# A change to a kernel

A Trainium2 kernel in raw Bass. Each change is traced through the code before it is run; then its result is given, and at the end why.

## The inputs

From the reference program:

~~~python
D_MODEL = 2048
BATCH = 1
SEQ = 256
DEPTH = 2
CHUNK = 64
N_MEM = 256
HEAD_DIM = 64
A_HEADS = 16
A_LEFT_CHUNKS = 8
A_BAND = (A_LEFT_CHUNKS + 1) * CHUNK
REL_CLIP = 128
B_HEADS = 16
B_KV_HEADS = 2
B_GROUP = B_HEADS // B_KV_HEADS
B_WINDOW = 128
B_LEFT_CHUNKS = B_WINDOW // CHUNK - 1
ROPE_THETA = 10000.0
A_W = A_HEADS * HEAD_DIM
B_QW = B_HEADS * HEAD_DIM
B_KW = B_KV_HEADS * HEAD_DIM
ATT_IN = 3 * A_W + B_QW + 2 * B_KW
ATT_OUT = A_W + B_QW
D_RNN = D_MODEL
RNN_BLOCKS = 16
RNN_BLOCK_W = D_RNN // RNN_BLOCKS
RNN_CONV = 4
LRU_C = 8.0
XA_HEADS = 4
XA_HEAD_DIM = 128
XA_W = XA_HEADS * XA_HEAD_DIM
D_FF = 5632
FFN_CONV = 3
EPS = 1e-6
N_ATT = (DEPTH + 1) // 2
N_REC = DEPTH // 2
kernel_name = "hybrid_chunked_relpos_swa_sink_rglru_convffn"
~~~

The reference program's inputs, by name, type and shape:

~~~text
x: float32 [1, 256, 2048]
mem: float32 [1, 256, 2048]
att_norm: float32 [1, 2048]
att_w_in: float32 [1, 2048, 4352]
att_a_qnorm: float32 [1, 64]
att_a_knorm: float32 [1, 64]
att_a_relbias: float32 [1, 16, 257]
att_b_qnorm: float32 [1, 64]
att_b_knorm: float32 [1, 64]
att_b_sinks: float32 [1, 16]
att_w_out: float32 [1, 2048, 2048]
rec_norm: float32 [1, 2048]
rec_w_in: float32 [1, 2048, 4096]
rec_conv_w: float32 [1, 4, 2048]
rec_conv_b: float32 [1, 2048]
rec_gate_a_w: float32 [1, 16, 128, 128]
rec_gate_a_b: float32 [1, 2048]
rec_gate_x_w: float32 [1, 16, 128, 128]
rec_gate_x_b: float32 [1, 2048]
rec_lambda: float32 [1, 2048]
rec_w_out: float32 [1, 2048, 2048]
mem_norm: float32 [2048]
xa_norm: float32 [2, 2048]
xa_wq: float32 [2, 2048, 512]
xa_wkv: float32 [2, 2048, 1024]
xa_qnorm: float32 [2, 128]
xa_knorm: float32 [2, 128]
xa_wo: float32 [2, 512, 2048]
ffn_norm: float32 [2, 2048]
ffn_w_up: float32 [2, 2048, 11264]
ffn_conv_w: float32 [2, 3, 11264]
ffn_conv_b: float32 [2, 11264]
ffn_w_down: float32 [2, 5632, 2048]
~~~

## The kernel

This version passes the check below. Parts that the changes do not touch are left out, as marked.

~~~python
import concourse.bass as bass
from concourse import mybir
from contextlib import ExitStack
import numpy as np
P = 128
D_MODEL, SEQ, N_MEM = 2048, 256, 256
KT = D_MODEL // P
TT = SEQ // P
CHUNK, HEAD_DIM = 64, 64
A_HEADS, B_HEADS, B_KV_HEADS, REL_CLIP = 16, 16, 2, 128
XA_HEADS, XA_DIM = 4, 128
XA_W = XA_HEADS * XA_DIM
A_W = A_HEADS * HEAD_DIM
D_FF = 5632
FT = D_FF // P
# ... lines 16 to 18 left out
SLOTS = 4
UE = 1024
COLS = 512
NEG = -1e30
SQ = 32
TOK_DOWN = FT // 2
X_TURNS = {8: (0, 0), 9: (0, 1), 10: (1, 0), 11: (1, 1)}
U_FULL = KT // 2
# ... lines 27 to 41 left out
HALO, RUN = 4, 4 + CHUNK
UP_ITER = FT // 4
MOVES = 16 * 16
FIRST_UNITS = [(b, u) for u in range(U_FULL - 2) for b in range(2)] + [(b, u) for b in range(2) for u in (U_FULL - 2, U_FULL - 1)]
FIRST_SQUARES = {1: (0,), 2: (1,), 3: (2, 3), 4: (4,), 5: (5, 6), 6: (7,)}
FIRST_ADDS = {5: ((0, 2, 2),), 7: ((4, 6, 2),), 8: ((0, 4, 2),), 9: ((0, 1, 1),)}
# ... lines 48 to 53 stand in the diff
        self.sem, self.n, self.i, self.per, self.at = sem, 0, None, 0, 0
    def mark(self, ins):
        ins.then_inc(self.sem, 1)
        self.n += 1
        return self.n
    def need(self, eng, n):
        eng.wait_ge(self.sem, n if self.i is None else n + self.i * self.per)
    def link(self, eng, ins):
        self.need(eng, self.mark(ins))
    def enter(self, i, per):
        self.i, self.per, self.at = i, per, self.n
# ... lines 65 to 67 left out
def trunk(nc, t):
    F, R = mybir.dt.float32, mybir.dt.float32r
    ALU, ACT, X = mybir.AluOpType, mybir.ActivationFunctionType, mybir.AxisListType.X
    ctx = ExitStack()
    with ctx:
        top = [(nc.sbuf_base + 63) // 64 * 64]
        def at(name, offset, shape, dt=F):
            return nc.alloc_sbuf_tensor_at(name, [P] + shape, dt, offset=offset)
        def size(shape):
            n = 4
            for s in shape:
                n *= s
            return (n + 31) // 32 * 32
# ... lines 81 to 84 left out
        def sem(name):
            return ctx.enter_context(nc.semaphore(name))
        XT = top[0]
        xT = sb("xT", [KT, SEQ])
        XG = top[0]
        xg_hl = sb("xg_hl", [KT, 2, SEQ], R)
        xg_hi, xg_lo = xg_hl[:, :, 0, :], xg_hl[:, :, 1, :]
        raw = sb("raw", [SLOTS, UE])
        w_hi = sb("w_hi", [SLOTS, UE], R)
        w_lo = sb("w_lo", [SLOTS, UE], R)
        AR = top[0]
        a_hl = sb("a_hl", [FT, 2, SEQ], R)
        a_hi, a_lo = a_hl[:, :, 0, :], a_hl[:, :, 1, :]
        y_iter = at("y_iter", AR, [UP_ITER, 4, 2, SEQ])
        y_hl = y_iter[:, :, :, :, :].rearrange("p i k h n -> p (i k) h n")
        R1 = AR + size([KT, 2, SEQ])
        R2 = R1 + size([FT - KT, SEQ])
        FFN = top[0]
        UT, ZT = FFN, FFN + size([4, 4, RUN])
        u_t = sb("u_t", [4, 4, RUN])
        z_t = sb("z_t", [4, 4, RUN])
        y_up = at("y_up", UT, [TT, COLS])
        u_dn = at("u_dn", UT, [TT, 4, 4, SQ])
        z_dn = at("z_dn", ZT, [4, TT, 4, SQ])
        kmem = [at("kmem0", FFN, [XA_HEADS, N_MEM]), sb("kmem1", [XA_HEADS, N_MEM])]
        vmem = [at("vmem0", FFN + 4096, [TT, XA_W]), sb("vmem1", [TT, XA_W])]
# ... lines 111 to 116 stand in the diff
        ones = sb("ones", [P])
        gains = sb("gains", [7, KT])
        fconv = sb("fconv", [FT * 2 * 4])
        rconst = sb("rconst", [KT, 8])
# ... lines 121 to 126 left out
        assert top[0] <= nc.sbuf_usable_end, (top[0], nc.sbuf_usable_end)
        memT = at("memT", FFN, [KT, N_MEM])
# ... lines 129 to 170 left out
        sqrt_t = at("sqrt_t", R1 + 20544, [4, SEQ])
        a_rec = at("a_rec", R2, [4, SEQ])
        u_rec = at("u_rec", R2 + 4096, [4, SEQ])
        g_rec = at("g_rec", R2 + 8192, [4, SEQ])
# ... lines 175 to 180 stand in the diff
        hi_done, lo_done, pe_unit = sem("hi_done"), sem("lo_done"), sem("pe_unit")
        gains_in, table_in, bias_in = sem("gains_in"), sem("table_in"), sem("bias_in")
        half_in, hi_half, ident_in = sem("half_in"), sem("hi_half"), sem("ident_in")
        mem_in = [sem(f"mem_in{j}") for j in range(4)]
# ... lines 185 to 198 left out
        proj_free = sem("proj_free")
# ... lines 200 to 202 left out
        up_out, zt_ready, ut_in, halo_done = sem("up_out"), sem("zt_ready"), sem("ut_in"), sem("halo_done")
        tap_done, mid_done, conv_done, gelu_done = sem("tap_done"), sem("mid_done"), sem("conv_done"), sem("gelu_done")
        g_ready, g_hi, g_lo = sem("g_ready"), sem("g_hi"), sem("g_lo")
# ... lines 206 to 208 left out
        a_ready, sqrt_ready, ix_ready, m_ready = sem("a_ready"), sem("sqrt_ready"), sem("ix_ready"), sem("m_ready")
        u_ready, h_ready, gp_ready = sem("u_ready"), sem("h_ready"), sem("gp_ready")
        ry_ready, ry_hi, ry_lo = sem("ry_ready"), sem("ry_hi"), sem("ry_lo")
        sp_exp, sp_done = sem("sp_exp"), sem("sp_done")
# ... lines 213 to 218 stand in the diff
        for name, n in (("tok", N_TOK), ("mem", N_MEMP), ("out0", N_OUT), ("xq0", N_XQ), ("xo0", N_XO), ("up0", N_UP), ("down0", N_DOWN),
                        ("rec", N_REC), ("out1", N_OUT), ("xq1", N_XQ), ("xo1", N_XO), ("up1", N_UP), ("down1", N_DOWN)):
            first[name] = c
# ... lines 222 to 227 stand in the diff
                        ("xo1", N_BLOCKS), ("down1", N_BLOCKS)):
            fblock[name] = n
            n += k
        cblock = {"rec": 0}
# ... lines 232 to 234 left out
        TOK = ["aq", "aq", "ak", "ak", "bkv", "bq", "bq", "av", "av"]
# ... lines 236 to 256 left out
        def times(k, i, per):
            return k if i is None else k + i * per
        def split_hi(act, c, i=None, per=0):
            s = c % SLOTS
            act.wait_ge(raw_full[s], times(16 * (c // SLOTS + 1), i, 16 * (per // SLOTS)))
            if c >= SLOTS:
                act.wait_ge(pe_unit, times(c - SLOTS + 1, i, per))
            nc.scalar.activation(w_hi[:, s, :], raw[:, s, :], ACT.Copy).then_inc(hi_done, 1)
        def split_lo(dve, c, i=None, per=0):
            s = c % SLOTS
# ... lines 267 to 272 stand in the diff
            for k in range(nk):
                if middle and k == nk // 2:
                    middle()
                w = slice(k * P, (k + 1) * P)
                for q, (a, b) in enumerate(((w_hi, hi), (w_hi, lo), (w_lo, hi))):
                    last = nc.tensor.matmul(ps[:, bank, 0:SEQ], a[:, s, w], b[:, k0 + k, :],
                                            start=start and k == 0 and q == 0, stop=stop and k == nk - 1 and q == 2)
            last.then_inc(pe_unit, 1)
        def pair_part(pe, c, k0, ks, x, bank, start, stop, i=None, per=0, ready=None, done=True):
            s = c % SLOTS
            pe.wait_ge(lo_done, times(c + 1, i, per))
# ... lines 284 to 296 left out
            if done:
                last.then_inc(pe_unit, 1)
        def pair_unit(pe, c, k0, x, bank, start, stop, i=None, per=0, ready=None):
            pair_part(pe, c, k0, range(4), x, bank, start, stop, i, per, ready)
        def sum_part(pe, c, ks, x, bank, ready, done=True):
            s = c % SLOTS
            pe.wait_ge(lo_done, c + 1)
# ... lines 304 to 310 left out
            if done:
                last.then_inc(pe_unit, 1)
        def token_unit(pe, c, k0, nk, hi, lo, bank, start, stop, ready=None, bank_free=None, i=None, per=0):
            s, n = c % SLOTS, UE // nk
            if c == 0:
                pe.wait_ge(hi_half, 1)
            else:
                pe.wait_ge(hi_done, times(c + 1, i, per))
            for k in range(nk):
                if ready:
                    ready(k0 + k)
                if c == 0 and k == 1:
                    pe.wait_ge(hi_done, 1)
                for tt in range(TT):
                    if bank_free and k == 0:
                        bank_free(tt)
                    for q, a in enumerate((hi, lo)):
                        nc.tensor.matmul(ps[:, bank + tt, 0:n], a[:, k0 + k, tt * P:tt * P + P], w_hi[:, s, k * n:k * n + n],
                                         start=start and k == 0 and q == 0, stop=False)
            pe.wait_ge(lo_done, times(c + 1, i, per))
            for k in range(nk):
                for tt in range(TT):
                    last = nc.tensor.matmul(ps[:, bank + tt, 0:n], hi[:, k0 + k, tt * P:tt * P + P], w_lo[:, s, k * n:k * n + n],
                                            start=False, stop=stop and k == nk - 1)
            last.then_inc(pe_unit, 1)
# ... lines 336 to 370 left out
        def bcast_act(act, n):
            act.wait_ge(rbc_ps, BC.index(n) + 1)
            nc.scalar.activation(r_bc[:, :], ps[:, 6, 0:SEQ], ACT.Copy).then_inc(rbc_ready, 1)
        def sum_squares(pool, src, tiles):
            ch = chains["pool"]
# ... lines 376 to 386 left out
        def _(sp):
            def unit(s, c):
                sp.dma_start(raw[:, s, :], t["w_stream"][c, :, :] if isinstance(c, int) else
                             t["w_stream"][bass.ds(c, 1), :, :].rearrange("a p n -> (a p) n")).then_inc(raw_full[s], 16)
            def x_part(j):
                k0, k1 = X_PARTS[j], X_PARTS[j + 1]
                sp.dma_start(xT[:, k0:k1, :], t["x_t"][:, k0:k1, :]).then_inc(x_in[j], 16)
            def tables(some):
                for dst, name in some:
                    sp.dma_start(dst, t[name]).then_inc(table_in if some is TABLES else ident_in, 16)
            half = UE // 2
            sp.dma_start(raw[:, 0, 0:half], t["w_stream"][0, :, 0:half]).then_inc(half_in, 16)
            x_part(0)
            sp.dma_start(raw[:, 0, half:UE], t["w_stream"][0, :, half:UE]).then_inc(raw_full[0], 16)
# ... lines 401 to 407 left out
            for c in range(SLOTS, 4 * SLOTS):
                sp.wait_ge(lo_done, c - SLOTS + 1)
# ... lines 410 to 414 left out
            sp.wait_ge(first_used, 2)
            tables(TABLES)
            def units(c0, c1):
                with sp.Fori(c0 // SLOTS, c1 // SLOTS) as i:
                    for s in range(SLOTS):
                        sp.wait_ge(lo_done, i * SLOTS + (s + 1 - SLOTS))
                        unit(s, i * SLOTS + s)
            x_moved = first["up1"] + 6 * SLOTS
            units(4 * SLOTS, x_moved)
            sp.wait_ge(xz_ready, len(X_TURNS))
            sp.wait_ge(xsq_ready, SQ_BEFORE["xo1"] + N_BLOCKS)
            for b in range(4):
                if b:
                    units(x_moved + (b - 1) * SLOTS, x_moved + b * SLOTS)
# ... lines 429 to 435 stand in the diff
                    sp.dma_start(t["out_t"][n, tt, :, :], x_tok[:, n, tt, :]).then_inc(out_done, 16)
            sp.wait_ge(out_done, 16 * 4 * TT)
        def flat(ap):
            return ap.rearrange("p a n -> p (a n)")
        def tiles_at(buf, first_tile, n, i=None, per=0):
            if i is None:
                return flat(buf[:, first_tile:first_tile + n, :])
            return flat(buf[:, bass.ds(i * per + first_tile, n), :])
        def pair_tiles(buf, first_tile, n, i=None, per=0):
            if i is None or isinstance(i, int):
# ... lines 446 to 462 left out
        AFTER = {"out0": XA0, "xo0": FFN0, "out1": XA1, "xo1": FFN1}
        UNITS = {"out0": U_BLOCK, "out1": U_BLOCK, "xo0": U_XA_OUT, "xo1": U_XA_OUT}
# ... lines 465 to 478 left out
        def _(pe):
            def transposes(nb):
# ... lines 481 to 489 left out
                for ft in range(B_KV_HEADS if kv else 4):
                    for tt in range(TT):
                        src = y_sq[:, tt, ft * P:(ft + 1) * P] if kv else y_tok[:, nb % 2, tt, ft * P:(ft + 1) * P]
# ... lines 493 to 519 left out
            def scores(g):
# ... lines 521 to 527 left out
                for j, tile in ((0, 0), (2, 0), (0, 1), (2, 1), (1, 1), (3, 1), (1, 0), (3, 0)):
                    part = slice((j % 2) * 64, (j % 2) * 64 + 64)
# ... lines 530 to 593 left out
            def out_section(name, ready, scale, base):
                units, c0 = UNITS[name], first[name]
# ... lines 596 to 598 left out
                def blocks(i, qs):
                    for q in qs:
                        pe.wait_ge(proj_free, times(fblock[name] + q + 1, i, 4))
                        for u in range(units):
                            pair_unit(pe, c0 + q * units + u, 4 * u, a_hl, 2 * (q % 2), u == 0, u == units - 1,
                                      i, 4 * units, tile_there)
# ... lines 605 to 622 left out
            def cross_attention(l):
                n, c0 = XA_NORM[l], first[f"xq{l}"]
                def head_scores(h):
                    pe.wait_ge(xq_ready, 4 * l + h + 1)
                    for tt in range(TT):
                        tok = slice(tt * P, (tt + 1) * P)
# ... lines 629 to 631 left out
                    for tt in range(TT):
                        tok = slice(tt * P, (tt + 1) * P)
# ... lines 634 to 654 left out
                pe.wait_ge(proj_free, fblock[f"xo{l}"] + 1)
                for u, (h, half) in enumerate(XQ_ORDER):
                    if h == 2 and half == 0:
                        pe.wait_ge(proj_free, fblock[f"xo{l}"] + 2)
# ... lines 659 to 683 left out
                for pos, (kind, j) in enumerate(WOVEN):
                    if kind == "x" and j >= 2:
                        if j >= 4:
                            pe.wait_ge(proj_free, fblock[f"xo{l}"] + 2 + (0, 2, 4, 5)[j - 4] + 1)
                        out_part(j, range(XA_HEADS))
                    if kind == "u":
                        if j == 0:
                            pe.wait_ge(proj_free, fblock[f"xo{l}"] + 2 + 1 + 1)
# ... lines 692 to 694 left out
            def up_section(l):
                c0 = first[f"up{l}"]
                def body(i):
                    for half in range(1 if i is None else 0, 2):
                        if i is None:
                            pe.wait_ge(proj_free, fblock[f"xo{l}"] + 2 + 3 + 1)
                        else:
                            pe.wait_ge(up_out, times(TT * (2 * l * UP_ITER + half - 1), i, 2 * TT))
                        for u in range(8):
                            token_unit(pe, c0 + 8 * half + u, 2 * u, 2, xg_hi, xg_lo, UP_BANK[half], u == 0, u == 7, None, None, i, U_UP)
                body(None)
                with pe.Fori(1, UP_ITER) as i:
                    body(i)
            def last_section():
                c0 = first["down1"]
# ... lines 710 to 725 stand in the diff
                    tok = slice(tt * P, (tt + 1) * P)
                    for k in range(2):
                        for q, (x, w) in enumerate(((a_hi, w_hi), (a_lo, w_hi), (a_hi, w_lo))):
                            last = nc.tensor.matmul(ps[:, 2 + tt, :], x[:, k0 + k, tok], w[:, s, k * COLS:(k + 1) * COLS],
                                                    start=False, stop=k == 1 and q == 2)
                    last.then_inc(tile_ps, 1)
            def down_section():
                def value_there(k):
                    if k % 4 == 0:
                        pe.wait_ge(g_lo, k // 4 + 1)
                for n in range(4):
                    if n < 2:
                        pe.wait_ge(proj_free, fblock["down0"] + n + 1)
# ... lines 739 to 750 left out
            def rec_section():
                c0, f0 = first["rec"], fblock["rec"]
                def block_units(half, c, i, hook=None, ready=None):
                    for u in range(2 * U_BLOCK):
                        q, k = 2 * half + u // U_BLOCK, 4 * (u % U_BLOCK)
                        if k == 0:
                            pe.wait_ge(proj_free, times(f0 + q + 1, i, 4))
# ... lines 758 to 795 left out
        def _(act):
            ch = chains["act"]
# ... lines 798 to 823 left out
            for c in range(N_TOK):
# ... lines 825 to 828 left out
                if c in EVAC:
# ... lines 830 to 836 left out
                    for tt in range(TT):
                        src, cols = ps[:, 2 * (b % 2) + tt, :], COLS
                        if TOK[b] == "bkv":
                            ch.link(act, A(bv[:, tt, :], src[:, P:2 * P], ACT.Copy, scale=r_tok[:, ATT, tt:tt + 1]))
                            cols = P
# ... lines 842 to 847 left out
                if c in EVAC and b in NORMED:
                    cols = P if TOK[b] == "bkv" else COLS
# ... lines 850 to 855 left out
                for nb, b in enumerate(NORMED):
                    if c == TURN[b] + 1:
                        act.wait_ge(yT_ps, nb + 1)
                        aux = 4 + 2 * (nb % 2)
                        for e in range(1 if TOK[b] == "bkv" else 2):
                            src = ps[:, aux + e, :]
# ... lines 862 to 887 left out
            def exps(g):
# ... lines 889 to 894 left out
                for x in range(8):
                    cols = slice(x * SEQ + (0 if g < 4 else CHUNK), (x + 1) * SEQ) if x < 4 else slice(4 * SEQ + (x - 4) * P, 4 * SEQ + (x - 3) * P)
# ... lines 897 to 934 left out
            def out_section(name):
                units, c0, n = UNITS[name], first[name], AFTER[name]
                def body(i, c0, b0):
                    for pos in range(4 * units):
# ... lines 939 to 943 left out
                        if q is not None:
                            act.wait_ge(xsq_used, times(SQ_BEFORE[name] + b0 + q, i, 4))
                            act.wait_ge(proj_free, times(fblock[name] + b0 + q + 3, i, 4))
                            for m in range(2):
                                k = 2 * (b0 + q) + m
                                dst = xg_hi[:, k, :] if i is None else flat(xg_hi[:, bass.ds(i * 8 + k, 1), :])
                                src = xT[:, k, :] if i is None else flat(xT[:, bass.ds(i * 8 + k, 1), :])
                                A(dst, src, ACT.Copy, scale=column(gains_flat, GAIN[n] * KT + k, i, 8)).then_inc(xg_h, 1)
                            part = 2 * (q % 2)
# ... lines 953 to 1000 left out
            def woven(l):
                c0, n, name = first[f"xo{l}"], (FFN0, FFN1)[l], f"xo{l}"
                for pos, (kind, j) in enumerate(WOVEN):
                    split_hi(act, c0 + pos + SLOTS)
                    if kind == "x":
# ... lines 1006 to 1009 left out
                        part = 2 * (j % 2)
# ... lines 1011 to 1037 left out
            def value_slot(l, i, u):
                if isinstance(i, int) and i == UP_ITER:
                    if u == VALUE_AT:
                        taps(l, i, 1, 1, range(4))
                    if u == VALUE_AT + 2:
                        value_hi(l, i, 1)
                    return
                if u in (VALUE_AT, VALUE_AT + 1):
                    x = 2 * (u - VALUE_AT)
                    taps(l, i, 1, 1, (x, x + 1))
                if u == VALUE_AT + 3:
                    value_hi(l, i, 1)
# ... lines 1050 to 1073 left out
            def rec_step(i, u):
# ... lines 1075 to 1108 left out
                if u == 13:
                    act.wait_ge(ry_ready, times(1, i, 1))
                    A(pair_tiles(a_hi, 0, 4, i, 4), u_rec[:, :, :], ACT.Copy).then_inc(ry_hi, 1)
            def down_tiles(n):
                act.wait_ge(pe_unit, first["down0"] + TOK_DOWN * (n + 1))
                if n:
                    act.wait_ge(proj_free, fblock["down0"] + 2 + n)
                else:
                    act.wait_ge(conv_done, 8 * UP_ITER)
                for tt in range(TT):
                    A(y_up[:, tt, :], ps[:, 2 * (n % 2) + tt, :], ACT.Copy).then_inc(dn_out, 1)
            def x_hi(n):
                act.wait_ge(proj_free, fblock["down0"] + 2 + n + 1)
# ... lines 1122 to 1135 left out
            def rec_section():
# ... lines 1137 to 1145 left out
                def body(i):
                    for u in range(2 * U_FULL):
                        rec_step(i, u)
                        split_hi(act, c0 + U_FULL + u + SLOTS, i, 2 * U_FULL)
# ... lines 1150 to 1152 left out
                for u in range(U_FULL):
                    rec_step(3, u)
                    split_hi(act, c0 + 7 * U_FULL + u + SLOTS)
            out_section("out0")
            cross_attention(0)
            up_section(0)
            down_section()
            rec_section()
# ... lines 1161 to 1170 stand in the diff
            V = nc.vector
            def low(dst, src, gain, hi, count):
                V.scalar_tensor_tensor(dst, src, gain, hi.bitcast(F), ALU.mult, ALU.subtract).then_inc(count, 1)
            def mem_tile(k):
                dve.wait_ge(mem_hi, k + 1)
                low(a_lo[:, k, :], memT[:, k, :], gains[:, GAIN[MEM], k:k + 1], a_hi[:, k, :], mem_lo)
# ... lines 1177 to 1179 left out
            def x_add(at, x, n):
                src = x_sq_first[:, x:x + n, :]
                dve.wait_ge(first_sq, x + n)
                V.tensor_tensor(x_sq_first[:, at:at + n, :], x_sq_first[:, at:at + n, :], src, ALU.add).then_inc(first_used, 1)
# ... lines 1184 to 1190 left out
            def mean_squares(nb, squares, hd):
# ... lines 1192 to 1197 left out
                V.tensor_scalar(ss[:, 0:TT * nh], ss[:, 0:TT * nh], 1.0 / hd, EPS, ALU.mult, ALU.add).then_inc(yvar_ready, 1)
            def by_head(nb, nh, hd):
                return rq[:, nb % 2, 0:TT * nh].rearrange("p (t h) -> p t h", t=TT).unsqueeze(3).to_broadcast([P, TT, nh, hd])
            for c in range(N_TOK):
# ... lines 1202 to 1214 left out
                if c == 9:
                    dve.wait_ge(first_used, 4)
                    V.tensor_tensor(acc[:, :], x_sq_first[:, 0, 0:SEQ], x_sq_first[:, 0, SEQ:2 * SEQ], ALU.add).then_inc(acc_ready, 1)
# ... lines 1218 to 1221 left out
                for nb, b in enumerate(NORMED):
                    hd, kv = HEAD_DIM, TOK[b] == "bkv"
                    cols = P if kv else COLS
# ... lines 1225 to 1228 left out
                    if c == EVAC[b] + 2:
                        dve.wait_ge(yrq_ready, nb + 1)
                        ins = V.tensor_tensor(y4, y4, by_head(nb, nh, hd), ALU.mult)
                        if b < 4:
                            ins.then_inc(yn_ready, 1)
# ... lines 1234 to 1250 left out
            def softplus():
                dve.wait_ge(sp_exp, 1)
                z, s1, s2, p = lam[:, 1, :], lam[:, 2, :], lam[:, 3, :], lam[:, 4, :]
# ... lines 1254 to 1355 left out
            def out_section(name):
                units, c0, n = UNITS[name], first[name], AFTER[name]
                def body(i, c0, b0):
                    if i is not None:
                        ch.enter(i, 4)
                    for pos in range(4 * units):
# ... lines 1362 to 1365 left out
                        if q is not None:
                            dve.wait_ge(pe_unit, times(c + 1, i, 4 * units))
                            x = tiles_at(xT, 2 * (b0 + q), 2, i, 8).rearrange("p (a n) -> p a n", a=2)
                            bank = 4 if name == "out1" and b0 == 0 and q == 2 else 2 * (q % 2)
# ... lines 1370 to 1372 left out
                        if q is not None:
                            dve.wait_ge(proj_free, times(fblock[name] + b0 + q + 3, i, 4))
                            for m in range(2):
                                k = 2 * (b0 + q) + m
                                dve.wait_ge(xg_h, times(XG_BEFORE[n] + k + 1, i, 8))
                                if i is None:
                                    dst, src, hi = xg_lo[:, k, :], xT[:, k, :], xg_hi[:, k, :]
                                else:
                                    dst, src, hi = (flat(z[:, bass.ds(i * 8 + k, 1), :]) for z in (xg_lo, xT, xg_hi))
# ... lines 1382 to 1461 left out
            def up_turn(l, i, half):
# ... lines 1463 to 1465 left out
                for tt in range(TT):
                    dve.wait_ge(up_out, times(TT * b + tt + 1, i, 2 * TT))
                    V.transpose(z_t[:, :, :, HALO:RUN].rearrange("p b k (i t) -> p t (b k) i", t=TT)[:, tt, :, :],
                                y_up[:, tt, :].rearrange("p (c j) -> p c j", j=SQ)).then_inc(zt_ready, 1)
            def conv(l, i, back, half, tiles):
# ... lines 1471 to 1473 left out
                for j, count in ((1, mid_done), (0, conv_done)):
                    for m in tiles:
                        dve.wait_ge(tap_done if j else mid_done, times(4 * b + m + 1, i, 8))
                        y = chunks(y_tile(half, m - 4 * back, i))
                        V.scalar_tensor_tensor(y, u_t[:, :, m, HALO - 2 + j:RUN - 2 + j], column(fconv, 4 * (4 * (1 - half) + m) - 32 * back + j, i, 32),
                                               y, ALU.mult, ALU.add).then_inc(count, 1)
            def product(l, i, back):
                b = l * UP_ITER - back
                dve.wait_ge(conv_done, times(8 * b + 8, i, 8))
                dve.wait_ge(gelu_done, times(b + 1, i, 1))
                gate, value = (pair_tiles(y_hl[:, :, half, :], -4 * back, 4, i, 4) for half in range(2))
                V.tensor_tensor(value, value, gate, ALU.mult).then_inc(g_ready, 1)
            def value_lo(l, i, back):
                dve.wait_ge(g_hi, times(l * UP_ITER - back + 1, i, 1))
                V.tensor_tensor(pair_tiles(a_lo, -4 * back, 4, i, 4), pair_tiles(y_hl[:, :, 1, :], -4 * back, 4, i, 4),
                                pair_tiles(a_hi, -4 * back, 4, i, 4).bitcast(F), ALU.subtract).then_inc(g_lo, 1)
            def value_slot(l, i, u):
                if isinstance(i, int) and i == UP_ITER:
                    if u == VALUE_AT:
                        conv(l, i, 1, 1, range(4))
                    if u == VALUE_AT + 1:
                        product(l, i, 1)
                    if u == VALUE_AT + 2:
                        value_lo(l, i, 1)
                    return
                if u in (VALUE_AT, VALUE_AT + 1):
                    x = 2 * (u - VALUE_AT)
                    conv(l, i, 1, 1, (x, x + 1))
                if u == VALUE_AT + 2:
                    product(l, i, 1)
                if u == VALUE_AT + 4:
                    value_lo(l, i, 1)
            def up_section(l):
# ... lines 1507 to 1525 left out
                with dve.Fori(2, UP_ITER) as i:
                    body(i)
            def x_turn(tt, half):
# ... lines 1529 to 1547 stand in the diff
                    V.tensor_tensor(x, x, ps[:, 2 + tt, :], ALU.add).then_inc(tile_done, 1)
            def rec_block(i, q):
                dve.wait_ge(cross_ready, times(cblock["rec"] + q + 1, i, 4))
                if q in (2, 3) and i is not None:
                    dve.wait_ge(ry_ready, i)
                part = 2 * (q % 2)
                dst = g_rec[:, part:part + 2, :] if q in (2, 3) else c_buf[:, part:part + 2, 3:3 + SEQ]
                V.tensor_tensor(dst, cross[:, :, :], ps[:, part:part + 2, 0:SEQ], ALU.add).then_inc(proj_free, 1)
                if q in (1, 3):
                    dve.wait_ge(proj_free, times(fblock["rec"] + q + 3, i, 4))
                    dst = g_rec[:, :, :] if q == 3 else c_buf[:, :, 3:3 + SEQ]
                    V.tensor_tensor(dst, dst, r_bc[:, :].unsqueeze(1).to_broadcast([P, 4, SEQ]),
                                    ALU.mult).then_inc(g_scaled if q == 3 else c_scaled, 1)
            def rec_taps(i, j):
                for m in range(4):
# ... lines 1563 to 1566 left out
                    V.scalar_tensor_tensor(xr[:, m, :], c_buf[:, m, j:j + SEQ], column(rconst_flat, 8 * m + j, i, 32),
                                           xr[:, m, :], ALU.mult, ALU.add).then_inc(tap_ready if j else xr_ready, 1)
            def rec_scan(i, u):
                a, s, x = flat(a_rec[:, :, :]), flat(sqrt_t[:, :, :]), flat(u_rec[:, :, :])
                if u == 9:
# ... lines 1572 to 1575 left out
                    V.scalar_tensor_tensor(x, a, 1.0, s, ALU.add, ALU.mult).then_inc(m_ready, 1)
# ... lines 1577 to 1589 left out
                if u == 13:
                    dve.wait_ge(ry_hi, times(1, i, 1))
                    V.tensor_tensor(pair_tiles(a_lo, 0, 4, i, 4), u_rec[:, :, :], pair_tiles(a_hi, 0, 4, i, 4).bitcast(F),
                                    ALU.subtract).then_inc(ry_lo, 1)
# ... lines 1594 to 1599 left out
            def down_turn(n):
                if n:
                    dve.wait_ge(du_in, MOVES * n)
                else:
                    dve.wait_ge(ut_in, 2 * UP_ITER * MOVES)
# ... lines 1605 to 1618 left out
            def x_lo(tiles):
# ... lines 1620 to 1673 left out
        def _(pool):
            ch = chains["pool"]
            G = nc.gpsimd
# ... lines 1677 to 1702 left out
            for nb, b in enumerate(NORMED):
# ... lines 1704 to 1712 left out
                if nb == 3:
                    G.engine_nop().then_inc(acc_ready, 1)
# ... lines 1715 to 1722 left out
            def out_section(name):
# ... lines 1724 to 1726 left out
                with pool.Fori(0, N_BLOCKS // 2) as i:
                    ch.enter(i, 2)
                    for q in range(2):
# ... lines 1730 to 1735 left out
                        G.tensor_tensor(total, total, squares[1], ALU.add).then_inc(xsq_used, 1)
                    ch.leave(N_BLOCKS // 2)
                pool.wait_ge(xsq_used, SQ_BEFORE[name] + N_BLOCKS + 1)
                G.engine_nop().then_inc(acc_ready, 1)
                if n not in XA_NORM:
                    stats_pool(pool, n)
            def cross_attention(l):
                stats_pool(pool, XA_NORM[l])
                for h in range(XA_HEADS):
                    pool.wait_ge(xvar_ready, 4 * l + h + 1)
                    G.tensor_tensor(xs[:, 2, h, :], xs[:, 1, h, :], neg_half[:, 0:TT], ALU.pow).then_inc(xrq_ready, 1)
            def halos(l):
                def moves(i, half):
                    pool.wait_ge(zt_ready, times(TT * (2 * l * UP_ITER + half + 1), i, 2 * TT))
# ... lines 1750 to 1754 left out
                def halo(i, half):
                    pool.wait_ge(ut_in, times(MOVES * (2 * l * UP_ITER + half + 1), i, 2 * MOVES))
                    one = ones[:, 0:24].rearrange("p (a k n) -> p a k n", a=3, k=4)
                    G.tensor_tensor(u_t[:, 1:4, :, HALO - 2:HALO], u_t[:, 0:3, :, RUN - 2:RUN], one, ALU.mult).then_inc(halo_done, 1)
# ... lines 1759 to 1762 left out
            def down_section():
                pool.wait_ge(ssq_ps, REC)
                ch.link(pool, G.memset(acc[:, :], 0.0))
                for n in range(4):
# ... lines 1767 to 1769 left out
                            for a in range(4):
                                pool.dma_start(u_dn[SQ * b:SQ * b + SQ, :, a, :, :].rearrange("p t k i -> p t (k i)"),
                                               z_dn[SQ * a:SQ * a + SQ, b, :, :, :].rearrange("p t k i -> p t (k i)")).then_inc(du_in, 16)
                    pool.wait_ge(proj_free, fblock["down0"] + 2 + n + 1)
# ... lines 1774 to 1779 stand in the diff
            def gate_inputs(i):
                pool.wait_ge(i_ready, times(4, i, 4))
                G.tensor_tensor(flat(i_gate[:, :, :]), flat(i_gate[:, :, :]), flat(xr[:, :, :]), ALU.mult).then_inc(ix_ready, 1)
# ... lines 1783 to 1786 left out
            pool.wait_ge(g_lo, UP_ITER)
            pool.dma_start(fconv[:, :], t["fconv1"]).then_inc(fconv_in, 16)
            down_section()
            pool.wait_ge(pe_unit, first["rec"])
# ... lines 1791 to 1793 left out
                pool.wait_ge(gates_ps, i)
                gate_load(i)
                gate_inputs(i)
            out_section("out1")
# ... lines 1798 to 1803 stand in the diff
        return w.reshape(k // (nk * P), nk, P, cols // n, n).transpose(3, 0, 2, 1, 4).reshape(-1, P, nk * n)
    def in_runs(w):
        return w.reshape(w.shape[0], -1, 4, 4, SQ).transpose(0, 1, 3, 2, 4).reshape(w.shape[0], -1)
    def by_squares(w):
        return w.reshape(-1, KT, 4, SQ).transpose(0, 2, 1, 3).reshape(-1, D_MODEL)
    def pairs(w, n, swap=False):
        k, cols = w.shape
        w = w.reshape(k, 2, cols // 2 // n, n)
        if swap:
            w = w[:, ::-1]
        return w.transpose(0, 2, 1, 3).reshape(k, cols)
# ... lines 1815 to 1817 left out
    parts = [qk[[U_FULL * b + u for b, u in FIRST_UNITS]], qk[len(FIRST_UNITS):], blocks(w_in[:, 4 * A_W:], 4, 2 * P),
             blocks(w_in[:, 3 * A_W:4 * A_W], 2, COLS), blocks(w_in[:, 2 * A_W:3 * A_W], 2, COLS),
             blocks(a["xa_wkv"][0], 2, COLS), blocks(a["xa_wkv"][1], 2, COLS), blocks(a["att_w_out"][0], 4, 2 * P)]
    for l in range(2):
        if l:
            parts += [blocks(pairs(a["rec_w_in"][0], COLS, swap=True), 4, 2 * P)]
            wo = blocks(a["rec_w_out"][0], 4, 2 * P)
            parts += [wo[[U_BLOCK * q + u for q, u in OUT1_ORDER]], wo[len(OUT1_ORDER):]]
        xq = blocks(a["xa_wq"][l], 8, P)
        xq = xq[[2 * h + half for h, half in XQ_ORDER]]
        xo, up = blocks(a["xa_wo"][l], 4, 2 * P), blocks(in_runs(pairs(a["ffn_w_up"][l], COLS, swap=True)), 2, COLS)
        woven = np.stack([(xo if kind == "x" else up)[j] for kind, j in WOVEN])
# ... lines 1830 to 1836 stand in the diff
def _by_tile(v):
    v = v.reshape(-1, v.shape[-1] // P, P)
    return v.transpose(2, 1, 0)
def _arrays(inp):
    a = {k: np.asarray(v) for k, v in inp.items()}
# ... lines 1842 to 1889 left out
~~~

## The check

Each version is built for the chip and then run in the instruction-level simulator with its race detector on. The run must end, and the outputs must be finite and agree with the reference within bounds. A version can fail by a data race, a semaphore race, a deadlock, NaN or inf, wrong values, a read of memory that it has not written, or a refusal by the build. The simulator fills memory that was never written with NaN and refuses most reads of bytes that still belong to an earlier tile. The race detector takes semaphore waits and drains, with what follows from them, as order. Queue order serves between TensorE's matmuls and transposes, except in the row-tile case below; on another engine it does not order a compute instruction's write after an earlier compute instruction's read, whatever the distance. It also counts as data races, when nothing orders them, two engines on one PSUM bank and 32-partition quadrant, reads included; two matmuls from different row tiles of one tiling mode into one bank and quadrant; and two Pool instructions in which different Q7 cores both read or both write the same 16 partitions, the cores being counted from each operand's start partition. A wait on an engine's compute instruction covers its earlier compute instructions. Most reads of SBUF or PSUM bytes last written under another tensor's name are refused, padding included.

## Change 1, to the kernel above

~~~diff
--- before.py
+++ after.py
@@ -48,6 +48,10 @@
 MEM_SUMS = {1: (0,), 2: (1, 2), 3: (3,)}
 XO_BANK = (0, 4, 2, 6, 0, 2, 0, 2)
 UP_BANK = (4, 6)
+PAIRED = 8
+LAST_ORDER = [[("c", u) for u in range(8, 12)] + [x for j in range(PAIRED) for x in (("s", j), ("c", 12 + j))] + [("c", 20), ("c", 21)],
+              [("c", 8)] + [x for j in range(PAIRED) for x in (("s", j), ("c", 9 + j))] + [("c", u) for u in range(17, 22)]]
+FORMS_AT = {4: 0, 13: 1, 19: 2, 25: 3}
 XQ_ORDER = [(0, 0), (1, 0), (0, 1), (2, 0), (1, 1), (3, 0), (2, 1), (3, 1)]
 class Chain:
     def __init__(self, sem):
@@ -111,6 +115,7 @@
         kmem_tok = [at("kmem_tok0", FFN, [TT, XA_W]), at("kmem_tok1", FFN + 2 * size([4, 4, RUN]), [TT, XA_W])]
         acc = sb("acc", [SEQ])
         rb = at("rb", top[0], [TT, P])
+        u_sum = at("u_sum", top[0], [COLS])
         sq = sb("sq", [SEQ])
         r_bc = sb("r_bc", [SEQ])
         ident = sb("ident", [P])
@@ -175,6 +180,10 @@
         gate_w = at("gate_w", R2 + 12288, [2, 4, P])
         x_turned = at("x_turned", AR + size([FT - 9, 2, SEQ]), [4, TT, KT, SQ])
         x_tok = at("x_tok", XT, [4, TT, COLS])
+        t_raw = at("t_raw", FFN + 2 * size([4, 4, RUN]), [2, UE])
+        s_f = at("s_f", XG, [PAIRED, 4, 2, P])
+        s_hl = at("s_hl", XG, [PAIRED, 4, 2, P], R)
+        a_f = s_f[:, :, :, :, :].rearrange("p a (k t) h n -> p (a k) t h n", t=TT)
         cross = at("cross", AR + size([FT - 1, 2, SEQ]), [2, SEQ])
         ps = ctx.enter_context(nc.psum_tensor("ps", [P, 8, COLS], F))
         raw_full = [sem(f"raw_full{s}") for s in range(SLOTS)]
@@ -213,6 +222,8 @@
         xz_ready, x_tok_in, tile_ps, tile_done = sem("xz_ready"), sem("x_tok_in"), sem("tile_ps"), sem("tile_done")
         dn_out, dz_ready, du_in, dt_ps = sem("dn_out"), sem("dz_ready"), sem("du_in"), sem("dt_ps")
         out_done = sem("out_done")
+        form_made, form_hi, form_lo = sem("form_made"), sem("form_hi"), sem("form_lo")
+        wsum_ready, p1_out, sum_done = sem("wsum_ready"), sem("p1_out"), sem("sum_done")
         chains = {n: Chain(sem(f"{n}_self")) for n in ("act", "dve", "pool")}
         first = {}
         c = 0
@@ -222,6 +233,24 @@
             assert c % SLOTS == 0
             c += n
         N_UNITS = c
+        LAST, SPLITS, RAW_OF = [], [], {}
+        c, n = first["down1"], 0
+        for q in range(2):
+            for kind, u in LAST_ORDER[q]:
+                LAST.append((q, kind, u, first["down1"] + len(SPLITS), n))
+                if kind == "c":
+                    SPLITS += [("w", c), ("w", c + 1)]
+                else:
+                    SPLITS += [("w", c), ("h", c + 1), ("t", n, 0), ("t", n, 1)]
+                    RAW_OF[n] = c
+                    n += 1
+                c += 2
+        assert c == N_UNITS
+        END = first["down1"] + len(SPLITS)
+        SPLIT_OF = {x[1]: first["down1"] + j for j, x in enumerate(SPLITS) if x[0] != "t"}
+        WSUM_SPLIT = {(x[1], x[2]): first["down1"] + j for j, x in enumerate(SPLITS) if x[0] == "t"}
+        SUMS_AT = {WSUM_SPLIT[PAIRED * (q + 1) - 1, 1] + SLOTS + j: (q, j) for q in range(2) for j in range(3)}
+        ADDS_AT = {e + b + SLOTS: (2 * q + b, e + b) for q, kind, u, e, _ in LAST if u == TOK_DOWN - 1 for b in range(2)}
         fblock = {}
         n = 0
         for name, k in (("out0", N_BLOCKS), ("xo0", N_BLOCKS), ("down0", 4), ("rec", 16), ("out1", N_BLOCKS),
@@ -267,6 +296,23 @@
             dve.wait_ge(hi_done, times(c + 1, i, per))
             nc.vector.tensor_tensor(w_lo[:, s, :], raw[:, s, :], w_hi[:, s, :].bitcast(F),
                                     ALU.subtract).then_inc(lo_done, 1)
+        def last_hi(act, e):
+            s, x = e % SLOTS, SPLITS[e - first["down1"]]
+            cols = slice(COLS if x[0] == "h" else 0, UE)
+            if x[0] == "t":
+                act.wait_ge(wsum_ready, 2 * x[1] + x[2] + 1)
+                src = t_raw[:, x[2], :]
+            else:
+                act.wait_ge(raw_full[x[1] % SLOTS], 16 * (x[1] // SLOTS + 1))
+                src = raw[:, x[1] % SLOTS, cols]
+            act.wait_ge(pe_unit, e - SLOTS + 1)
+            nc.scalar.activation(w_hi[:, s, cols], src, ACT.Copy).then_inc(hi_done, 1)
+        def last_lo(dve, e):
+            s, x = e % SLOTS, SPLITS[e - first["down1"]]
+            cols = slice(COLS if x[0] == "h" else 0, UE)
+            src = t_raw[:, x[2], :] if x[0] == "t" else raw[:, x[1] % SLOTS, cols]
+            dve.wait_ge(hi_done, e + 1)
+            nc.vector.tensor_tensor(w_lo[:, s, cols], src, w_hi[:, s, cols].bitcast(F), ALU.subtract).then_inc(lo_done, 1)
         def feature_unit(pe, c, k0, nk, hi, lo, bank, start, stop, middle=None):
             s = c % SLOTS
             pe.wait_ge(lo_done, c + 1)
@@ -429,7 +475,14 @@
                 for a in range(4):
                     sp.dma_start(x_tok[SQ * a:SQ * a + SQ, b, :, :].rearrange("p t n -> p (t n)"),
                                  x_turned[SQ * b:SQ * b + SQ, a, :, :, :].rearrange("p t k j -> p (t k j)")).then_inc(x_tok_in, 16)
-            units(x_moved + 3 * SLOTS, N_UNITS)
+            units(x_moved + 3 * SLOTS, first["down1"])
+            for c in range(first["down1"], N_UNITS):
+                old = c - SLOTS
+                sp.wait_ge(lo_done, SPLIT_OF.get(old, old) + 1)
+                for n, c0 in RAW_OF.items():
+                    if old in (c0, c0 + 1):
+                        sp.wait_ge(wsum_ready, 2 * n + 2)
+                unit(c % SLOTS, c)
             for n in range(4):
                 for tt in range(TT):
                     sp.wait_ge(tile_done, TT * n + tt + 1)
@@ -710,16 +763,53 @@
                 def value_there(k):
                     if k % 4 == 0:
                         pe.wait_ge(g_lo, UP_ITER + k // 4 + 1)
-                for n in range(4):
-                    if n < 2:
-                        pe.wait_ge(proj_free, fblock["down1"] + n + 1)
-                    else:
-                        pe.wait_ge(tile_done, TT * (n - 1))
-                    bank = 2 * (n % 2)
-                    for u in range(TOK_DOWN - (n == 3)):
-                        token_unit(pe, c0 + TOK_DOWN * n + u, 2 * u, 2, a_hi, a_lo, bank, u == 0, u == TOK_DOWN - 1,
-                                   value_there if n == 0 else None)
-                c = N_UNITS - 1
+                def product(e, cols, form, bank, start, stop, done):
+                    x_hi, x_lo = form
+                    s = e % SLOTS
+                    if done is None:
+                        for q, x in enumerate((x_hi, x_lo)):
+                            nc.tensor.matmul(ps[:, bank, :], x, w_hi[:, s, cols], start=start and q == 0, stop=False)
+                        return None
+                    return nc.tensor.matmul(ps[:, bank, :], x_hi, w_lo[:, s, cols], start=False, stop=stop)
+                def paired(u, e, n):
+                    j = n % PAIRED
+                    first_cols, second_cols = slice(0, COLS), slice(COLS, UE)
+                    def a_part(k, tt):
+                        tok = slice(tt * P, (tt + 1) * P)
+                        return a_hi[:, 2 * u + k, tok], a_lo[:, 2 * u + k, tok]
+                    def s_part(f):
+                        return s_hl[:, u, f, 0, :], s_hl[:, u, f, 1, :]
+                    if j % 2 == 0:
+                        pe.wait_ge(form_lo, min(n // 2, PAIRED // 2 - 1) + 1)
+                    if j == 0:
+                        if n:
+                            pe.wait_ge(sum_done, 1)
+                        else:
+                            pe.wait_ge(up_out, TT * 4 * UP_ITER)
+                    work = (((first_cols, a_part(0, 0), 4), (second_cols, a_part(1, 0), 0)),
+                            ((second_cols, s_part(3), 2),),
+                            ((first_cols, s_part(0), 5), (second_cols, s_part(1), 6)),
+                            ((first_cols, s_part(2), 7), (second_cols, a_part(1, 1), 1)))
+                    for x, products in enumerate(work):
+                        pe.wait_ge(hi_done, e + x + 1)
+                        for cols, form, bank in products:
+                            product(e + x, cols, form, bank, j == 0 and bank >= 4, False, None)
+                        pe.wait_ge(lo_done, e + x + 1)
+                        for cols, form, bank in products:
+                            last = product(e + x, cols, form, bank, False, j == PAIRED - 1 and bank >= 4, True)
+                        last.then_inc(pe_unit, 1)
+                pe.wait_ge(proj_free, fblock["down1"] + 2)
+                for q, kind, u, e, n in LAST:
+                    if kind == "s":
+                        paired(u, e, n)
+                        continue
+                    begin, end = u == PAIRED, u == TOK_DOWN - 1
+                    for b in range(2):
+                        if q and b and end:
+                            continue
+                        token_unit(pe, e + b, 2 * u, 2, a_hi, a_lo, 2 * b, begin, end, value_there if q == 0 and b == 0 else None,
+                                   (lambda tt, b=b: pe.wait_ge(tile_done, 2 * b + tt + 1)) if q and begin else None)
+                c = END - 1
                 s, k0 = c % SLOTS, FT - 2
                 pe.wait_ge(lo_done, c + 1)
                 for tt in range(TT):
@@ -1161,10 +1251,22 @@
             out_section("out1")
             cross_attention(1)
             up_section(1)
-            for c in range(first["down1"], N_UNITS - SLOTS):
-                split_hi(act, c + SLOTS)
-                if c < first["down1"] + 9:
-                    value_slot(1, UP_ITER, c - first["down1"])
+            for e in range(first["down1"] + SLOTS, END):
+                pos = e - SLOTS - first["down1"]
+                if e in SUMS_AT and SUMS_AT[e][1] == 0:
+                    q = SUMS_AT[e][0]
+                    act.wait_ge(pe_unit, e - SLOTS + 1)
+                    if q:
+                        act.wait_ge(sum_done, q)
+                    A(u_sum[:, :], ps[:, 4, :], ACT.Copy).then_inc(p1_out, 1)
+                last_hi(act, e)
+                if pos < 9:
+                    value_slot(1, UP_ITER, pos)
+                if pos in FORMS_AT:
+                    b = FORMS_AT[pos]
+                    act.wait_ge(form_made, b + 1)
+                    A(s_hl[:, 2 * b:2 * b + 2, :, 0, :].rearrange("p a f n -> p (a f) n"),
+                      s_f[:, 2 * b:2 * b + 2, :, 1, :].rearrange("p a f n -> p (a f) n"), ACT.Copy).then_inc(form_hi, 1)
         @block.vector
         def _(dve):
             ch = chains["dve"]
@@ -1529,19 +1631,48 @@
                 ks = slice(half * KT // 2, (half + 1) * KT // 2)
                 V.transpose(x_turned[:, :, tt, ks, :].rearrange("p a k j -> p k a j"),
                             xT[:, ks, tt * P:(tt + 1) * P].rearrange("p k (a i) -> p k a i", a=4)).then_inc(xz_ready, 1)
+            def tile_adds(n):
+                for tt in range(TT):
+                    x = x_tok[:, n, tt, :]
+                    V.tensor_tensor(x, x, ps[:, 2 * (n % 2) + tt, :], ALU.add).then_inc(tile_done, 1)
+            def product_sums(q, part):
+                n0, n1 = 2 * q, 2 * q + 1
+                if part == 0:
+                    ch.link(dve, V.tensor_tensor(x_tok[:, n0, 0, :], x_tok[:, n0, 0, :], ps[:, 4, :], ALU.add))
+                    dve.wait_ge(p1_out, q + 1)
+                    ch.link(dve, V.tensor_tensor(u_sum[:, :], u_sum[:, :], ps[:, 6, :], ALU.add))
+                    ch.link(dve, V.tensor_tensor(x_tok[:, n1, 0, :], x_tok[:, n1, 0, :], u_sum[:, :], ALU.add))
+                if part == 1:
+                    ch.link(dve, V.tensor_tensor(u_sum[:, :], u_sum[:, :], ps[:, 7, :], ALU.add))
+                    x = x_tok[:, n0:n1 + 1, 1, :]
+                    ch.link(dve, V.tensor_tensor(x, x, u_sum[:, :].unsqueeze(1).to_broadcast([P, 2, COLS]), ALU.add))
+                if part == 2:
+                    x = x_tok[:, n1, :, :]
+                    ins = V.tensor_tensor(x, x, ps[:, 5, :].unsqueeze(1).to_broadcast([P, TT, COLS]), ALU.add)
+                    ins.then_inc(sum_done, 1)
+                    dve.wait_ge(sum_done, q + 1)
             def last_section():
                 c0 = first["down1"]
-                for c in range(c0, N_UNITS):
-                    n, u = (c - c0) // TOK_DOWN, (c - c0) % TOK_DOWN
-                    if u == 0 and n:
-                        dve.wait_ge(pe_unit, c)
-                        for tt in range(TT):
-                            x = x_tok[:, n - 1, tt, :]
-                            V.tensor_tensor(x, x, ps[:, 2 * (n - 1) % 4 + tt, :], ALU.add).then_inc(tile_done, 1)
-                    if c + SLOTS < N_UNITS:
-                        split_lo(dve, c + SLOTS)
-                    if c < c0 + 9:
-                        value_slot(1, UP_ITER, u)
+                for e in range(c0 + SLOTS, END + SLOTS):
+                    pos = e - SLOTS - c0
+                    if e in SUMS_AT:
+                        q, part = SUMS_AT[e]
+                        dve.wait_ge(pe_unit, WSUM_SPLIT[PAIRED * (q + 1) - 1, 1] + 1)
+                        product_sums(q, part)
+                    if e in ADDS_AT and ADDS_AT[e][0] < 3:
+                        n, done = ADDS_AT[e]
+                        dve.wait_ge(pe_unit, done + 1)
+                        tile_adds(n)
+                    if e < END:
+                        last_lo(dve, e)
+                    if pos < 9:
+                        value_slot(1, UP_ITER, pos)
+                    if pos in FORMS_AT:
+                        b = FORMS_AT[pos]
+                        dve.wait_ge(form_hi, b + 1)
+                        V.tensor_tensor(s_hl[:, 2 * b:2 * b + 2, :, 1, :].rearrange("p a f n -> p (a f) n"),
+                                        s_f[:, 2 * b:2 * b + 2, :, 1, :].rearrange("p a f n -> p (a f) n"),
+                                        s_hl[:, 2 * b:2 * b + 2, :, 0, :].rearrange("p a f n -> p (a f) n").bitcast(F), ALU.subtract).then_inc(form_lo, 1)
                 for tt in range(TT):
                     dve.wait_ge(tile_ps, tt + 1)
                     x = x_tok[:, 3, tt, :]
@@ -1774,6 +1905,39 @@
                     sum_squares(pool, xT, range(4 * n, 4 * n + 4))
                 G.engine_nop().then_inc(acc_ready, 1)
                 stats_pool(pool, REC)
+            def forms(b):
+                if b == 0:
+                    pool.wait_ge(pe_unit, first["down1"])
+                    pool.wait_ge(g_lo, UP_ITER + PAIRED // 2)
+                ch.link(pool, G.tensor_tensor(a_f[:, 4 * b:4 * b + 4, :, 0, :],
+                                              a_hi[:, 4 * b:4 * b + 4, :].rearrange("p k (t n) -> p k t n", t=TT).bitcast(F),
+                                              a_lo[:, 4 * b:4 * b + 4, :].rearrange("p k (t n) -> p k t n", t=TT).bitcast(F), ALU.add))
+                a11, a21, a12, a22 = (s_f[:, 2 * b:2 * b + 2, f, 0, :] for f in range(4))
+                s1, s2, s3, s4 = (s_f[:, 2 * b:2 * b + 2, f, 1, :] for f in range(4))
+                ch.link(pool, G.tensor_tensor(s1, a21, a22, ALU.add))
+                ch.link(pool, G.tensor_tensor(s2, s1, a11, ALU.subtract))
+                G.tensor_tensor(s3, a11, a21, ALU.subtract)
+                G.tensor_tensor(s4, a12, s2, ALU.subtract).then_inc(form_made, 1)
+            def weight_sums(n):
+                c = RAW_OF[n]
+                (b11, b21), (b12, b22) = ((raw[:, x % SLOTS, 0:COLS], raw[:, x % SLOTS, COLS:UE]) for x in (c, c + 1))
+                (t1, t2), (t3, t4) = ((t_raw[:, h, 0:COLS], t_raw[:, h, COLS:UE]) for h in range(2))
+                for x in (c, c + 1):
+                    pool.wait_ge(raw_full[x % SLOTS], 16 * (x // SLOTS + 1))
+                if n:
+                    pool.wait_ge(lo_done, WSUM_SPLIT[n - 1, 0] + 1)
+                ch.link(pool, G.tensor_tensor(t1, b12, b11, ALU.subtract))
+                G.tensor_tensor(t2, b22, t1, ALU.subtract).then_inc(wsum_ready, 1)
+                if n:
+                    pool.wait_ge(lo_done, WSUM_SPLIT[n - 1, 1] + 1)
+                G.tensor_tensor(t3, b22, b12, ALU.subtract)
+                pool.wait_ge(wsum_ready, 2 * n + 1)
+                G.tensor_tensor(t4, b21, t2, ALU.subtract).then_inc(wsum_ready, 1)
+            def last_section():
+                for n in RAW_OF:
+                    if n < PAIRED // 2:
+                        forms(n)
+                    weight_sums(n)
             def gate_load(i):
                 src = t["gate_w"][:, 0, :, :, :] if i is None else t["gate_w"][:, bass.ds(i, 1), :, :, :].rearrange("p q w m n -> p (q w) m n")
                 pool.dma_start(gate_w[:, :, :, :], src).then_inc(gate_w_in, 16)
@@ -1798,6 +1962,7 @@
             cross_attention(1)
             out_section("xo1")
             halos(1)
+            last_section()
 def _stream(inp):
     def blocks(w, nk, n):
         k, cols = w.shape
@@ -1830,7 +1995,10 @@
         parts += [xq, woven, up[len(WOVEN) - N_XO:]]
         down = a["ffn_w_down"][l]
         down = by_squares(down) if l else np.concatenate([in_runs(down[:, :3 * COLS]), down[:, 3 * COLS:]], 1)
-        parts += [blocks(down, 2, COLS)]
+        down = blocks(down, 2, COLS)
+        if l:
+            down = down[[TOK_DOWN * (2 * q + b) + u for q in range(2) for _, u in LAST_ORDER[q] for b in range(2)]]
+        parts += [down]
     return np.ascontiguousarray(np.concatenate(parts, 0))
 def _feature_major(x):
     return np.ascontiguousarray(x.T.reshape(-1, P, x.shape[0]).transpose(1, 0, 2))
~~~

### Trace

1. The diff, hunk by hunk.
 - Constants: `PAIRED = 8`, `LAST_ORDER`, `FORMS_AT`.
 - `u_sum` [512], placed over `sq` and `r_bc`.
 - `t_raw` [2, 1024], past `u_t`/`z_t`; `s_f`/`s_hl`, over `xg_hl`.
 - Six new semaphores.
 - Tables `LAST`, `SPLITS`, `RAW_OF`, `SPLIT_OF`, `WSUM_SPLIT`, `SUMS_AT`, `ADDS_AT`, `END`.
 - `last_hi`/`last_lo`: raw slot and w slot now differ.
 - SP: its own loop over the down1 units, waiting on `lo_done` and `wsum_ready`.
 - PE: `product`, `paired`, PSUM banks 0 to 7.
 - Act: copies bank 4 to `u_sum`, splits the forms.
 - DVE: `tile_adds`, `product_sums`, form remainders.
 - Pool: `forms`, `weight_sums`.
 - `_stream`: down1 blocks reordered.

2. Counts. `TOK_DOWN` is 22. `LAST_ORDER[0]` has 4 + 16 + 2 = 22 entries and `[1]` has 1 + 16 + 5 = 22. Each holds 14 "c" and 8 "s", so each q gives 28 + 32 = 60 splits; `END` is first + 120 while units number 88, matching `assert c == N_UNITS`. Relative to first: in q=0, s_j is at 8+6j, so s7 is at 50..53 and c21 at 58, 59. In q=1, c8 is at 60, 61, s_j at 62+6j, s7 at 104..107 and c21 at 118, 119. `SUMS_AT` holds 57, 58, 59 and 111, 112, 113. `ADDS_AT` holds 62, 63 and 122, 123; n=3 is skipped and is taken by the tail with `tile_ps`.

3. Space. `s_f` is 8·4·2·128·4 = 32768 bytes, exactly `xg_hl` (16·2·256·4). `t_raw` is 8192 bytes at FFN + 8704, over `kmem1` and `vmem1` of 4096 each. `u_sum` is 2048 bytes over `sq` and `r_bc` of 1024 each. No space grows.

4. Names. Is a byte read under a name that did not write it? `forms` writes `s_f` h=0 and h=1. Act reads `s_f` h=1 and writes `s_hl` h=0; DVE reads `s_f` h=1 and `s_hl` h=0, and writes `s_hl` h=1 in place. PE reads only `s_hl`, after `form_lo`. `u_sum` and `t_raw` are written before they are read. `forms` starts after `pe_unit >= first["down1"]`, which covers the matmuls that read xg. Each read has a writer of its own name.

5. Pool hazards. Does t2 of n overwrite what t4 of n-1 still reads? `ch.link` on t1 of n waits for Pool's own count, and that covers earlier Pool instructions, t4 included. Act's and DVE's reads of `t_raw[:, 0, :]` are covered by `lo_done, WSUM_SPLIT[n - 1, 0] + 1`, since the DVE remainder waits on `hi_done`. t3 is guarded by the second such wait. The t4 read of t2 follows `wsum_ready, 2 * n + 1`. The raw slot is refilled only after `wsum_ready, 2 * n + 2`. The operands are SBUF only, and all start at partition 0. Closed.

6. Could forms stall the pipeline? At pos 4 (e=8) Act waits for `form_made` 1, which needs only `pe_unit` first and `g_lo` UP_ITER+4. At pos 13 (e=17, the second t of s1) `last_hi` has already needed wsum(1), which comes after forms(1). At pos 19 (e=23, s2) wsum(2) implies forms(2); at pos 25 (e=29, s3) wsum(3) implies forms(3). PE needs `form_lo` 1, 2, 3, 4 at e=8, 20, 32, 44, and they are made at e=8, 17, 23, 29. SP's unit 12 needs the split of unit 8 and `wsum_ready` 2. No cycle is found.

7. Bank reuse. PE at e=60 waits for `tile_done` 1, which DVE gives at e=62 before `last_lo(62)`; the hi part of 61 needs only `pe_unit` 58. At e=61 it waits for `tile_done` 3, given at DVE e=63 after `pe_unit` 60; `last_hi(62)` needs `pe_unit` 59. Paired n=8 at e=62 waits for `sum_done` 1, given at DVE e=59. Banks 4 to 7 first open after `up_out` 4·TT·UP_ITER. Closed.

8. The evacuation of bank 4 at e=57. Act runs `act.wait_ge(pe_unit, e - SLOTS + 1)`, which is first+54, then `A(u_sum[:, :], ps[:, 4, :], ACT.Copy).then_inc(p1_out, 1)`. DVE waits for `pe_unit` `WSUM_SPLIT[7, 1] + 1`, also first+54, and then `product_sums` begins with `V.tensor_tensor(x_tok[:, n0, 0, :], x_tok[:, n0, 0, :], ps[:, 4, :], ALU.add)`. Only after that comes `dve.wait_ge(p1_out, q + 1)`. Both engines read bank 4 on all 128 partitions. Does anything order the two reads?

9. Act before DVE: DVE's latest wait on Act ahead of its read is `hi_done` for e=56, in `last_lo(56)`. Act issues its bank 4 copy after that `last_hi(56)`, so the hi count does not cover it; `p1_out` is waited for one instruction too late. The `pe_unit` value 54 depends on splits up to 53 only. DVE before Act: for q=0 Act waits for nothing from DVE beyond what lies behind `pe_unit` 54; the DVE read increments only DVE's own chain, and Act does not wait on that. So the two reads are unordered in both directions, released by the same PE count.

10. Does a read against a read matter? The check counts two engines on one bank and quadrant, reads included, and the Trainium skill's PSUM page says that a ScalarE read with a VectorE read on one bank and quadrant raises a collision and mostly returns wrong data. At q=1, e=111, Act adds a wait for `sum_done` 1, which is DVE's previous round, so the same pair recurs unordered there. The later DVE reads of banks 6, 7 and 5 have no Act counterpart.

11. Remaining places. The winograd terms agree in indexing: f = 2k+t gives A11, A21, A12, A22, matching the unpacking. `product_sums` chains its `u_sum` updates through links, and PE's rewrite of bank 4 waits for `sum_done`, which follows DVE's wait on `p1_out`. No other fault appears.

12. Weighing. Slots, names, waits on forms and bank reuse hold. The unordered Act and DVE reads of PSUM bank 4 at e=57 rest on printed lines and hold on every schedule for a detector that takes only waits and drains, with what follows from them, as order between two engines. The forecast is a data race there.

Verdict before the run: it fails with a data race (chance of passing: 4 in 100).

### Result

The version failed with a data race.

~~~text
PsumBankConflict: PSUM bank conflict (core 0): DVE READ(ps) and the earlier Activation READ(ps) both use PSUM bank 4, partitions 0-31, and nothing orders them: the earlier instruction is Activation instruction #1538 and engine DVE is only synchronized with Activation instructions through #1537.
Prior Instruction I-11785 : ACT Activation wait:S[pe_unit]>=754 out=[dt.float32@u_sum_69_set:[[512, 128], [1, 512]]] in=[dt.float32@ps_set+2048:[[4096, 128], [1, 512]], 0, 1, 0] func=ActivationFunctionType.Copy  update:S[p1_out]++1
Current Instruction I-15174 : DVE TensorTensor wait:S[pe_unit]>=754 out=[dt.float32@x_tok_132_set:[[4096, 128], [1, 512]]] in=[dt.float32@x_tok_132_set:[[4096, 128], [1, 512]], dt.float32@ps_set+2048:[[4096, 128], [1, 512]]] op=AluOpType.add  update:S[dve_self]++1
~~~

## Trying a fix

Steps 8 and 9 found this fault. The message's Activation #1538 is the `u_sum` copy that increments `p1_out`; DVE, the reader of bank 4 with `dve_self`, is synchronized only through #1537. Both wait for `pe_unit` 754. DVE must take `p1_out` before its first add, in both rounds.

~~~diff
--- before.py
+++ after.py
@@ -1639,6 +1639,6 @@
                 n0, n1 = 2 * q, 2 * q + 1
                 if part == 0:
+                    dve.wait_ge(p1_out, q + 1)
                     ch.link(dve, V.tensor_tensor(x_tok[:, n0, 0, :], x_tok[:, n0, 0, :], ps[:, 4, :], ALU.add))
-                    dve.wait_ge(p1_out, q + 1)
                     ch.link(dve, V.tensor_tensor(u_sum[:, :], u_sum[:, :], ps[:, 6, :], ALU.add))
                     ch.link(dve, V.tensor_tensor(x_tok[:, n1, 0, :], x_tok[:, n1, 0, :], u_sum[:, :], ALU.add))
~~~

With the wait first, the Act read of bank 4 precedes the DVE read for both values of `q`. Act's copy needs only the PE count and, in the second round, the previous `sum_done`, so the earlier wait closes no cycle. No count or space changes. The later reads of banks 5, 6 and 7 have no Act partner. The remaining risk is a second fault in left-out lines, such as the order of `x_tok` or of the bytes under `u_sum`. Chance of passing: 85 in 100.

The patched version passed the check.

The run confirms that the one moved wait is enough for the check; the patched version was not run on a chip. The patch cures the fault: DVE reads bank 4 only after Act's copy, in both rounds, since the wait counts `q + 1`. It gives up only the chance of DVE's first add running before or during Act's copy; the missing order between the two reads was the fault itself. No other printed place needs the same mend. The forecast named left-out lines only as a risk.

## Why change 1 failed

The check's rule decides the case: two engines on one PSUM bank and 32-partition quadrant need an order, reads included. Before the change DVE alone evacuated the `down1` banks, so its waits on PE (`pe_unit`, and `tile_ps` for the last tiles) were enough; the added Act copy made a second reader.

A chip would be harmed if the reads overlap: the Trainium skill's PSUM page measured ScalarE and VectorE reads on one bank and quadrant raising `PSUM_COLLISION`, with mostly wrong data. This kernel on a chip: not run.

The trace in hindsight. Steps 8 and 9 decided it, and they hold. The message confirms the 54 of step 8 (754 with `down1` starting at 700) and step 9's claim that the `hi_done` wait stops one Act instruction short. Step 3's layout leans on the `sb` helper, whose lines are left out. The patched version leaves slots, forms, bank reuse and the `weight_sums` waits as they were, so its pass settles those doubts for the check; the chip is not settled by it. The failing run stopped before step 10's second-round pair; the patched version orders that pair as well.

To carry over. When a change lets two engines evacuate one PSUM bank and quadrant after the same matmul count, check that waits order one engine's read after the other's, directly or through other engines, since reads against reads there also collide; a wait that comes only after the later engine's read does not order that read.
